# A change to a kernel

A Trainium2 kernel in Tile. Each change is traced through the code before it is run; then its result is given, and at the end why.

## The reference

~~~python
import jax, jax.numpy as jnp
from jax import lax
import numpy as np
D_MODEL = 1024
BATCH = 1
SEQ = 2048
DEPTH = 1
MIX_WIDTH = D_MODEL
HEAD_DIM = 64
ATTN_WIDTH = MIX_WIDTH // 2
ATTN_HEADS = ATTN_WIDTH // HEAD_DIM
SGU_WIDTH = MIX_WIDTH - ATTN_WIDTH
SGU_GROUP_DIM = 64
SGU_GROUPS = SGU_WIDTH // SGU_GROUP_DIM
SGU_CHUNK = 128
DILATED_PATTERNS = ((128, 1), (512, 4), (2048, 16))
BLOCK_Q = 128
ROPE_THETA = 500000.0
ROT_DIM = HEAD_DIM // 4
ROT_HALF = ROT_DIM // 2
D_FF = ((8 * D_MODEL // 3 + 255) // 256) * 256
IN_PROJ_WIDTH = 3 * ATTN_WIDTH + 2 * SGU_WIDTH
RMS_EPS = 1e-6
LN_EPS = 1e-5
kernel_name = "hymba_dilated_attn_gmlp_sandwich_block"
def rms_norm(x, gain):
    xf = x.astype(jnp.float32)
    y = xf * lax.rsqrt(jnp.mean(xf * xf, axis=-1, keepdims=True) + RMS_EPS)
    return (y * gain.astype(jnp.float32)).astype(x.dtype)
def layer_norm(x, gain, bias):
    xf = x.astype(jnp.float32)
    mu = jnp.mean(xf, axis=-1, keepdims=True)
    xc = xf - mu
    y = xc * lax.rsqrt(jnp.mean(xc * xc, axis=-1, keepdims=True) + LN_EPS)
    return (y * gain.astype(jnp.float32) + bias.astype(jnp.float32)).astype(x.dtype)
def partial_rotary(x, positions):
    inv_freq = ROPE_THETA ** (-jnp.arange(0, ROT_DIM, 2, dtype=jnp.float32) / ROT_DIM)
    ang = positions.astype(jnp.float32)[:, :, None, None] * inv_freq
    cos, sin = jnp.cos(ang), jnp.sin(ang)
    xf = x.astype(jnp.float32)
    x1 = xf[..., :ROT_HALF]
    x2 = xf[..., ROT_HALF:ROT_DIM]
    out = jnp.concatenate([x1 * cos - x2 * sin, x2 * cos + x1 * sin, xf[..., ROT_DIM:]], axis=-1)
    return out.astype(x.dtype)
def dilated_window_attention(q, k, v, window, dilation):
    B, H, S, Dh = q.shape
    L = S // dilation
    W = window // dilation
    nblk = -(-L // BLOCK_Q)
    Lp = nblk * BLOCK_Q
    def strided(t):
        return t.reshape(B, H, L, dilation, Dh).transpose(0, 1, 3, 2, 4)
    qs, ks, vs = strided(q), strided(k), strided(v)
    qs = jnp.pad(qs, ((0, 0), (0, 0), (0, 0), (0, Lp - L), (0, 0)))
    kv_pad = ((0, 0), (0, 0), (0, 0), (W, Lp - L), (0, 0))
    kp = jnp.pad(ks, kv_pad)
    vp = jnp.pad(vs, kv_pad)
    blk = jnp.arange(nblk)[:, None]
    col = jnp.arange(BLOCK_Q + W)[None, :]
    idx = blk * BLOCK_Q + col
    kb = kp[:, :, :, idx]
    vb = vp[:, :, :, idx]
    qb = qs.reshape(B, H, dilation, nblk, BLOCK_Q, Dh)
    scale = 1.0 / np.sqrt(HEAD_DIM)
    s = jnp.einsum('bhrnqd,bhrnkd->bhrnqk', qb, kb,
                   preferred_element_type=jnp.float32) * scale
    row = jnp.arange(BLOCK_Q)[:, None]
    dist = row + W - jnp.arange(BLOCK_Q + W)[None, :]
    key_pos = jnp.arange(nblk)[:, None, None] * BLOCK_Q + jnp.arange(BLOCK_Q + W)[None, None, :] - W
    mask = (dist >= 0)[None] & (dist <= W)[None] & (key_pos >= 0)
    s = jnp.where(mask, s, jnp.finfo(jnp.float32).min)
    m = jnp.max(s, axis=-1, keepdims=True)
    p = jnp.exp(s - m)
    denom = jnp.sum(p, axis=-1, keepdims=True)
    o = jnp.einsum('bhrnqk,bhrnkd->bhrnqd', p, vb.astype(jnp.float32)) / denom
    lse = (m + jnp.log(denom))[..., 0]
    o = o.reshape(B, H, dilation, Lp, Dh)[:, :, :, :L]
    lse = lse.reshape(B, H, dilation, Lp)[:, :, :, :L]
    o = o.transpose(0, 1, 3, 2, 4).reshape(B, H, S, Dh)
    lse = lse.transpose(0, 1, 3, 2).reshape(B, H, S)
    return o, lse
def dilated_mixture_attention(q, k, v):
    outs, lses = [], []
    for window, dilation in DILATED_PATTERNS:
        o, lse = dilated_window_attention(q, k, v, window, dilation)
        outs.append(o)
        lses.append(lse)
    wts = jax.nn.softmax(jnp.stack(lses, axis=0), axis=0)
    o = jnp.sum(wts[..., None] * jnp.stack(outs, axis=0), axis=0)
    return o.astype(q.dtype)
def spatial_gating(u, v, ln_gain, ln_bias, w_spatial, b_spatial):
    B, S, _ = u.shape
    u = jax.nn.gelu(u, approximate=False)
    v = layer_norm(jax.nn.gelu(v, approximate=False), ln_gain, ln_bias)
    vc = v.reshape(B, S // SGU_CHUNK, SGU_CHUNK, SGU_GROUPS, SGU_GROUP_DIM)
    causal = jnp.tril(jnp.ones((SGU_CHUNK, SGU_CHUNK), dtype=bool))
    w = jnp.where(causal[None], w_spatial, 0.0).astype(v.dtype)
    mixed = jnp.einsum('gij,bnjgc->bnigc', w, vc) + b_spatial.T[:, :, None].astype(v.dtype)
    return u * mixed.reshape(B, S, SGU_WIDTH)
def setup_inputs(seed: int = 0) -> dict:
    key = jax.random.key(seed)
    ks = jax.random.split(key, 20)
    f32 = jnp.float32
    def nrm(k, shape, scale):
        return jax.random.normal(k, shape, f32) * scale
    def gain(k, width):
        return 1.0 + 0.05 * jax.random.normal(k, (DEPTH, width), f32)
    x = jax.random.normal(ks[0], (BATCH, SEQ, D_MODEL), f32)
    offsets = jax.random.randint(ks[1], (BATCH, 1), 0, 4096, dtype=jnp.int32)
    positions = (jnp.arange(SEQ, dtype=jnp.int32)[None, :] + offsets).astype(jnp.int32)
    return {
        "x": x,
        "positions": positions,
        "pre_mix_norm": gain(ks[2], D_MODEL),
        "w_in": nrm(ks[3], (DEPTH, D_MODEL, IN_PROJ_WIDTH), D_MODEL ** -0.5),
        "sgu_ln_gain": gain(ks[4], SGU_WIDTH),
        "sgu_ln_bias": nrm(ks[5], (DEPTH, SGU_WIDTH), 0.02),
        "sgu_w_spatial": nrm(ks[6], (DEPTH, SGU_GROUPS, SGU_CHUNK, SGU_CHUNK), 0.5 * SGU_CHUNK ** -0.5),
        "sgu_b_spatial": 1.0 + nrm(ks[7], (DEPTH, SGU_GROUPS, SGU_CHUNK), 0.1),
        "attn_out_norm": gain(ks[8], ATTN_WIDTH),
        "sgu_out_norm": gain(ks[9], SGU_WIDTH),
        "w_out": nrm(ks[10], (DEPTH, MIX_WIDTH, D_MODEL), MIX_WIDTH ** -0.5),
        "post_mix_norm": gain(ks[11], D_MODEL),
        "pre_ffn_norm": gain(ks[12], D_MODEL),
        "w_gate": nrm(ks[13], (DEPTH, D_MODEL, D_FF), D_MODEL ** -0.5),
        "w_up": nrm(ks[14], (DEPTH, D_MODEL, D_FF), D_MODEL ** -0.5),
        "w_down": nrm(ks[15], (DEPTH, D_FF, D_MODEL), D_FF ** -0.5),
        "post_ffn_norm": gain(ks[16], D_MODEL),
    }
def reference(x, positions, pre_mix_norm, w_in, sgu_ln_gain, sgu_ln_bias, sgu_w_spatial,
              sgu_b_spatial, attn_out_norm, sgu_out_norm, w_out, post_mix_norm,
              pre_ffn_norm, w_gate, w_up, w_down, post_ffn_norm):
    B, S, _ = x.shape
    for l in range(DEPTH):
        h = rms_norm(x, pre_mix_norm[l])
        proj = h @ w_in[l]
        q, k, v_a, u, v_s = jnp.split(
            proj, [ATTN_WIDTH, 2 * ATTN_WIDTH, 3 * ATTN_WIDTH, 3 * ATTN_WIDTH + SGU_WIDTH], axis=-1)
        q = partial_rotary(q.reshape(B, S, ATTN_HEADS, HEAD_DIM), positions).transpose(0, 2, 1, 3)
        k = partial_rotary(k.reshape(B, S, ATTN_HEADS, HEAD_DIM), positions).transpose(0, 2, 1, 3)
        v_a = v_a.reshape(B, S, ATTN_HEADS, HEAD_DIM).transpose(0, 2, 1, 3)
        attn = dilated_mixture_attention(q, k, v_a)
        attn = attn.transpose(0, 2, 1, 3).reshape(B, S, ATTN_WIDTH)
        sgu = spatial_gating(u, v_s, sgu_ln_gain[l], sgu_ln_bias[l],
                             sgu_w_spatial[l], sgu_b_spatial[l])
        mixed = jnp.concatenate([rms_norm(attn, attn_out_norm[l]),
                                 rms_norm(sgu, sgu_out_norm[l])], axis=-1)
        y = mixed @ w_out[l]
        x = x + rms_norm(y, post_mix_norm[l])
        h = rms_norm(x, pre_ffn_norm[l])
        f = (jax.nn.silu(h @ w_gate[l]) * (h @ w_up[l])) @ w_down[l]
        x = x + rms_norm(f, post_ffn_norm[l])
    return x
_drawn_inputs = setup_inputs
def setup_inputs(seed=0):
    import zlib
    import numpy as np
    out = dict(_drawn_inputs(seed))
    spreads = {}
    factors = {'sgu_ln_gain': 6.077, 'sgu_ln_bias': 32.533}
    for name, (base, spread) in spreads.items():
        noise = np.random.default_rng([zlib.crc32(name.encode()), seed]).standard_normal(out[name].shape)
        drawn = base * np.exp(spread * noise) if base else spread * noise
        out[name] = __import__('jax').numpy.asarray(drawn.astype(out[name].dtype))
    for name, factor in factors.items():
        out[name] = (out[name] * factor).astype(out[name].dtype)
    return out
~~~

## The kernel

This version passes the check below. Parts that the changes do not touch are left out, as marked.

~~~python
from contextlib import ExitStack
from itertools import islice
import numpy as np
import concourse.bass as bass
import concourse.tile as tile
from concourse import mybir
from concourse.masks import make_identity
F32 = mybir.dt.float32
F32R = mybir.dt.float32r
I32 = mybir.dt.int32
AF = mybir.ActivationFunctionType
ALU = mybir.AluOpType
PSUM = bass.MemoryType.PSUM
DRAM = bass.MemoryType.DRAM
P = 128
SEQ = 2048
DM = 1024
NM = 4
TB = 512
NH = 8
HD = 64
DFF = 2816
NFF = DFF // P
NG = NFF // 2
PROD = (1, 2, 5, 6, 3, 7, 4)
KT = DM // P
NEG = -1.0e30
RMS_EPS = 1e-6
# ... lines 29 to 32 left out
    for _ in range(n):
# ... lines 34 to 57 left out
W_RAW = 3
HP_W = 1000
HP_E = 1000
HP_Q = 200
HP_O = 100
HP_P = -20
WARM = 24
W_KEPT = 10
SU_AT = 1
XR = 1
# ... lines 68 to 82 stand in the diff
C_TRIL = 1152
C_FREQ = 1280
C_W = 1281
class Body:
    def __init__(self, tc, ctx, t):
        self.tc, self.nc, self.ctx, self.t = tc, tc.nc, ctx, t
        self.const = ctx.enter_context(tc.tile_pool(name="const", bufs=1))
        self.dram = ctx.enter_context(tc.tile_pool(name="scr", bufs=1, space=DRAM))
        self.early = ExitStack()
        self.psd = self.early.enter_context(tc.tile_pool(name="psd", bufs=4, space=PSUM))
        self.psq = self.early.enter_context(tc.tile_pool(name="psq", bufs=2, space=PSUM))
        self.psv = self.early.enter_context(tc.tile_pool(name="psv", bufs=2, space=PSUM))
        self.tiny = ctx.enter_context(tc.tile_pool(name="tiny", bufs=1))
        self.wp = self.early.enter_context(tc.tile_pool(name="wp", bufs=1))
        d = self.dram
        self.kT = [[d.tile([512, TB], F32, name=f"kT{m}_{s}") for s in range(2)] for m in range(NM)]
        self.qT = [[d.tile([512, TB], F32, name=f"qT{m}_{s}") for s in range(2)] for m in range(NM)]
        self.vD = [d.tile([NH, TB, P], F32, name=f"vD{m}") for m in range(NM)]
        self.wc = [[[d.tile([P, 512], F32, name=f"wc{c}_{k}_{s}") for s in range(2)] for k in range(KT)]
                   for c in range(5)]
        self.seen = [False] * 5
        self.h = [None] * NM
# ... lines 105 to 113 stand in the diff
        self.hD = d.tile([KT, 2, P, TB], F32, name="hD")
        self.rA = [d.tile([2 * TB], F32, name=f"rA{x}") for x in range(2)]
    def dma(self, out, in_):
        if out.dtype == F32R:
            out = out.bitcast(F32)
        if in_.dtype == F32R:
            in_ = in_.bitcast(F32)
        self.nc.sync.dma_start(out, in_)
    def rstd(self, ss, n, inv_n, eps, name, parts=P):
        v = self.nc.vector
        a = self.tiny.tile([parts, n], F32, name=name + "_a", tag="rs_a", bufs=2, padded_shape=[P, 32])
        y = self.tiny.tile([parts, n], F32, name=name + "_y", tag="rs_y", bufs=5, padded_shape=[P, 32])
        w = self.tiny.tile([parts, n], F32, name=name + "_w", tag="rs_w", bufs=2, padded_shape=[P, 32])
        v.tensor_scalar(a, ss, inv_n, eps, ALU.mult, ALU.add)
        v.tensor_scalar(y.bitcast(I32), a.bitcast(I32), 1, None, ALU.logical_shift_right)
        v.tensor_scalar(y.bitcast(I32), y.bitcast(I32), -1, 0x5F3759DF, ALU.mult, ALU.add)
        for _ in range(3):
            v.scalar_tensor_tensor(w, y, -0.5, y, ALU.mult, ALU.mult)
            v.tensor_tensor(w, w, a, ALU.mult)
            v.scalar_tensor_tensor(y, w, 1.5, y, ALU.add, ALU.mult)
        return y
    def wtile(self, src, perm=False, shape=None, save=None, pool=None, bufs=None):
        nc = self.nc
        pool, bufs = (pool, bufs) if pool else (self.wp, W_SPL)
        raw = self.wp.tile([P, 512], F32, name="w_raw", tag="w_raw", bufs=W_RAW)
        hi = pool.tile([P, 512], F32R, name="w_hi", tag="w_hi", bufs=bufs)
        lo = pool.tile([P, 512], F32R, name="w_lo", tag="w_lo", bufs=bufs)
        dst = raw if shape is None else raw.rearrange("p (a b) -> p a b", a=shape)
# ... lines 142 to 162 left out
    def group(self, nk, load, mms, evac, tail=2):
        nc = self.nc
        banks = [self.psd.tile([P, 512], F32, name="d", tag="d") for _ in range(4)]
        def emit(k, w, b):
            ops = mms(k, w, b)
            for j, (lhsT, rhs) in enumerate(ops):
                nc.tensor.matmul(banks[b], lhsT, rhs, start=(k == 0 and j == 0),
                                 stop=(k == nk - 1 and j == len(ops) - 1))
        for k in range(nk - tail):
            w = load(k)
            for b in range(4):
                emit(k, w, b)
            yield
        ws = [load(k) for k in range(nk - tail, nk)]
        for b in range(4):
            for k in range(nk - tail, nk):
                emit(k, ws[k - nk + tail], b)
            with self.tc.high_priority(HP_E):
                evac(b, banks[b])
            yield
# ... lines 183 to 188 left out
    def setup_gains(self):
        nc, t, c, pool = self.nc, self.t, self.const, self.su_pool
        self.gT = c.tile([P, 40], F32, name="gT")
# ... lines 192 to 196 left out
        ps = self.psq.tile([P, 512], F32, name="qk", tag="qk")
# ... lines 198 to 212 left out
        for scale, nparts in ((2048.0, 4), (1.0, 3)):
# ... lines 214 to 226 left out
        for src, dst in ((s, self.sinD), (c, self.cosD)):
# ... lines 228 to 236 left out
        for half in range(2):
# ... lines 238 to 247 left out
    def prep(self, src, pool, tag, gcol, hi, lo, r=None, first=False):
        nc = self.nc
        def load(n):
            xs[n] = pool.tile([P, 4, 512], F32, name="xs", tag=tag[0], bufs=tag[1])
            for j in range(4):
                self.dma(xs[n][:, j, :], src[j * P:(j + 1) * P, 512 * n:512 * n + 512])
                yield
        xs = [None, None]
        if r is None:
            ss = self.tiny.tile([P, 2, 4], F32, name="ss", tag="ss", bufs=4)
            if first:
                drain(load(0), load(1))
# ... lines 260 to 285 left out
    def stats(self, m, pool):
        nc = self.nc
        ss = self.tiny.tile([P, 2, 4], F32, name="ss", tag="ss", bufs=4)
        for n in range(2):
            for j in range(4):
                xr = pool.tile([P, 512], F32, name="xst", tag="xst", bufs=2)
# ... lines 292 to 296 left out
        self.r0[m] = self.tiny.tile([P, 4], F32, name="r0", tag="r0", bufs=2)
# ... lines 298 to 304 left out
    def ip_load2(self, c, pool):
# ... lines 306 to 308 left out
        def load(k):
            kept[k] = self.wtile(w_in[k, :, c * 512:(c + 1) * 512], perm=c < 2, pool=pool, bufs=W_KEPT)
            return kept[k]
# ... lines 312 to 319 left out
    def ip_start(self, m, pool, first=False):
        hh, hl = self.ip_tiles(m, pool)
        yield from self.prep(self.t["x"][0, m * TB:(m + 1) * TB], self.ip, ("big", 4), 0, hh, hl, self.r0[m], first)
# ... lines 323 to 327 left out
    def ip_again(self, m):
        h = self.ip_tiles(m, self.ip)
        for k in range(KT):
            for i in range(2):
                self.dma(h[i][k], self.hD[k, i])
            yield
# ... lines 334 to 339 left out
    def feat(self, m):
        hh, hl = self.h[m]
        def mms(k, w, b):
            s = slice(b * P, (b + 1) * P)
            return ((w[0][:, s], hh[k]), (w[0][:, s], hl[k]), (w[1][:, s], hh[k]))
        return mms
    def rotary(self, m, pool, tabs, n=1):
        rows = slice(m * TB, (m + 1) * TB)
        cs = pool.tile([P, TB], F32, name="cs", tag="cs", bufs=n)
        sn = pool.tile([P, TB], F32, name="sn", tag="sn", bufs=n)
        for half in range(2):
# ... lines 351 to 353 left out
    def ip_kq(self, m, sec, load, tabs):
        nc, pool, v = self.nc, self.ip, self.nc.vector
        scr = (self.qT, self.kT)[sec][m]
        def evac(b, ps):
            cs, sn = tabs[m]
            oh = pool.tile([P, TB], F32R, name="io", tag="io", bufs=4)
            ol = pool.tile([P, TB], F32R, name="io", tag="io", bufs=4)
            ohv, olv, src = self.s4(oh), self.s4(ol), self.i4(ps)
            if b == 0:
                u = pool.tile([P, TB], F32, name="rot", tag="io", bufs=4)
                w = pool.tile([P, TB], F32, name="rot", tag="io", bufs=4)
                v.scalar_tensor_tensor(u[0:64], ps[64:128], -1.0, sn[64:128], ALU.mult, ALU.mult)
                v.tensor_tensor(u[64:128], ps[0:64], sn[0:64], ALU.mult)
                v.tensor_tensor(w, ps, cs, ALU.mult)
                v.tensor_tensor(w, w, u, ALU.add)
                src = self.i4(w)
            nc.scalar.copy(ohv, src)
            v.tensor_tensor(olv, src, ohv.bitcast(F32), ALU.subtract)
            self.dma(scr[0][b * P:(b + 1) * P, :], oh)
            self.dma(scr[1][b * P:(b + 1) * P, :], ol)
        yield from self.group(KT, load, self.feat(m), evac)
    def ip_v(self, m, load):
        nc, pool, v = self.nc, self.ip, self.nc.vector
        def evac(b, ps):
            pv = ps.rearrange("p (h e d) -> p h e d", h=4, e=2)
            for e in range(2):
                vo = pool.tile([P, 4, 2, HD], F32R, name="io", tag="io", bufs=4)
                nc.scalar.copy(vo[:, :, e, :], pv[:, :, e, :])
                v.tensor_tensor(vo[:, :, 1 - e, :], pv[:, :, e, :], vo[:, :, e, :].bitcast(F32), ALU.subtract)
                self.dma(self.vD[m][e::2, b * P:(b + 1) * P, :].rearrange("h p d -> p h d"),
                         vo.rearrange("p h s d -> p h (s d)"))
        yield from self.group(KT, load, self.tok(m), evac)
    def ip_qkv(self, m):
        tabs = {}
        self.rotary(m, self.ip, tabs)
        yield from self.ip_kq(m, 1, self.ip_load(1), tabs)
        yield from self.ip_kq(m, 0, self.ip_load(0), tabs)
        yield from self.ip_v(m, self.ip_load(2))
    def ip_su(self, m):
# ... lines 393 to 421 left out
    def ip_gate(self, m):
# ... lines 423 to 425 left out
        ws = pool.tile([P, 2, 8, P], F32R, name="ws", tag="big", bufs=4)
        self.dma(ws, self.wsD)
        for _ in range(GATE_LAG):
# ... lines 429 to 450 left out
        for _ in range(GATE_LAG):
# ... lines 452 to 470 left out
    def stacks(self, x, h):
        nc, pool = self.nc, self.ap
        nkm = 2 * (x + 1)
        def rows(scr):
# ... lines 475 to 477 left out
        ks = [pool.tile([P, TB], F32R, name="ks", tag="ks", bufs=4) for _ in range(nkm)]
# ... lines 479 to 551 left out
    def scores(self, x, h, st):
        nc, v, pool = self.nc, self.nc.vector, self.ap
        ks, k1, nf, qs, ql = self.stacks(x, h)
# ... lines 555 to 563 left out
        for r in range(4):
            for pr in range(x + 1):
                us = []
                for m in (2 * pr, 2 * pr + 1) if pr < x else (2 * pr + 1, 2 * pr):
                    last = m == 2 * x + 1
# ... lines 569 to 631 left out
    def mix(self, x, h, st, pair):
# ... lines 633 to 644 left out
        if h % 2 == 0:
            pair["at"] = pool.tile([P, 1024], F32, name="at", tag="at", bufs=1)
            pair["un"] = pool.tile([P, 1024], F32, name="un2", tag="un2", bufs=1)
            pair["rb"] = pool.tile([P, 1024], F32, name="rb", tag="rb", bufs=1)
        at, un2, rb = pair["at"], pair["un"], pair["rb"]
        seen = set()
        cnt = 0
        for phase in range(2):
# ... lines 653 to 662 left out
            last = {b: len(outs) - 1 - outs[::-1].index(b) for b in (0, 1)}
            cnt = 0
            todo = []
# ... lines 666 to 733 left out
        self.to_row(red[0:32], dd, "dn")
        self.dma(rb[A], dd.partition_broadcast(64))
        if h % 2 == 1:
            for mm in range(2):
                c = slice(512 * mm, 512 * mm + 512)
                v.tensor_tensor(at[:, c], at[:, c], un2[:, c], ALU.add)
                t3 = at[:, c].rearrange("p (i r) -> p r i", r=4)
                v.tensor_tensor(t3, t3, rb.rearrange("p (r m i) -> p r m i", r=4, m=2)[:, :, mm, :], ALU.mult)
                self.dma(self.aT[2 * x + mm][h // 2], at[:, c])
            if h == 1:
                nc.scalar.activation(self.ssq[x], at, AF.Square)
            else:
                nc.scalar.activation(un2, at, AF.Square)
                v.tensor_tensor(self.ssq[x], self.ssq[x], un2, ALU.add)
        yield
    def attn_norm(self, x):
        red = self.lanes(self.ssq[x], ALU.add, "an")
# ... lines 751 to 757 stand in the diff
        grow = []
        for n in range(2):
# ... lines 760 to 766 stand in the diff
            if i < 8:
# ... lines 768 to 773 stand in the diff
                v.tensor_tensor(y[n][:, b, :], ps, grow[n], ALU.mult)
            yield from self.group(n_k, lambda k, n=n: load(k, n), ops, evac)
        for i in range(XR):
            fetch(i)
# ... lines 778 to 802 stand in the diff
                    self.dma(raw, self.aT[m][kt])
                    v.tensor_tensor(raw, raw, rb, ALU.mult)
                    g = self.gT[:, 8 + kt:9 + kt]
                    nc.scalar.activation(ah[kt], raw, AF.Copy, scale=g)
                    v.scalar_tensor_tensor(al[kt], raw, g, ah[kt].bitcast(F32), ALU.mult, ALU.subtract)
                else:
                    self.dma(raw, self.sT[m][kt - 4])
                    nc.scalar.copy(ah[kt], raw)
                    v.tensor_tensor(al[kt], raw, ah[kt].bitcast(F32), ALU.subtract)
        w_out = t["w_out"][0].rearrange("(k p) c -> k p c", p=P)
        def ops(k, w, b):
            s = slice(b * P, (b + 1) * P)
            k = order[k]
# ... lines 816 to 822 stand in the diff
        lo = self.fw.tile([P, 512], F32R, name="wl", tag="wl", bufs=F_SPL)
        hv, lv = hi, lo
        if len(src.shape) == 3:
            hv, lv = (t.rearrange("p (a b) -> p a b", a=src.shape[1]) for t in (hi, lo))
        with self.tc.high_priority(HP_W):
            nc.scalar.copy(hv, src)
            nc.vector.tensor_tensor(lv, src, hv.bitcast(F32), ALU.subtract)
        return hi, lo
    def gain_b(self, i, ps, slot, b=None):
        nc, v, q = self.nc, self.nc.vector, self.nc.gpsimd
        A, B, D, E = (slot(n) for n in range(4))
        with self.tc.high_priority(HP_E):
            if i == 1:
                nc.scalar.copy(A, ps)
            elif i == 2:
                v.tensor_tensor(E, ps, A, ALU.add)
            elif i == 5:
                nc.scalar.copy(B, ps)
            elif i in (6, 4):
                v.tensor_tensor(A, ps, A, ALU.add)
            elif i == 3:
                v.tensor_tensor(D, ps, A, ALU.add)
                q.tensor_tensor(D, D, B, ALU.add)
# ... lines 846 to 854 stand in the diff
        self.th = th
        def keep(i, kt, src):
            hi = self.hp.tile([P, TB], F32R, name="th", tag="th", bufs=28)
            lo = self.hp.tile([P, TB], F32R, name="tl", tag="tl", bufs=28)
# ... lines 859 to 878 stand in the diff
            keep(2, kt, b21)
            keep(3, kt, b22)
            yield
            q.tensor_tensor(b11, b12, b11, ALU.subtract)
            q.tensor_tensor(b12, b22, b12, ALU.subtract)
            q.tensor_tensor(b22, b22, b11, ALU.subtract)
            q.tensor_tensor(b21, b21, b22, ALU.subtract)
            keep(5, kt, b11)
            keep(7, kt, b12)
            yield
# ... lines 889 to 906 stand in the diff
                with self.tc.high_priority(HP_W):
                    q.tensor_tensor(s1, a21, a22, ALU.add)
                    q.tensor_tensor(s2, s1, a11, ALU.subtract)
                    q.tensor_tensor(s4, a12, s2, ALU.subtract)
                    q.tensor_tensor(s3, a11, a21, ALU.subtract)
                left = {1: a11, 2: a12, 3: s4, 4: a22, 5: s1, 6: s2, 7: s3}
                slots = [pool.tile([P, TB], F32, name="fs", tag="fs", bufs=F_OUT) for _ in range(4)]
                for i in PROD:
                    hi, lo = self.split(left[i])
                    ps = self.psf.tile([P, 512], F32, name="d", tag="d", bufs=6)
                    for k in range(4):
                        c = slice(k * P, k * P + P)
                        h, l = self.th[i][k]
                        for n, (a, b) in enumerate(((hi, h), (hi, l), (lo, h))):
                            nc.tensor.matmul(ps, a[:, c], b, start=(k == 0 and n == 0), stop=(k == 3 and n == 2))
# ... lines 922 to 927 stand in the diff
            a12, a22, a21, a11 = both[1]
            s1, s2, s4 = (pool.tile([P, TB], F32, name="fc", tag="fc", bufs=F_CMB) for _ in range(3))
            q.tensor_tensor(s1, a21, a22, ALU.add)
            q.tensor_tensor(s2, s1, a11, ALU.subtract)
# ... lines 932 to 951 stand in the diff
        grow = pool.tile([P, 2, 512], F32, name="gr", tag="gr", bufs=1)
        self.dma(grow.rearrange("p n c -> p (n c)"), t["post_ffn_norm"][0].partition_broadcast(P))
        ss = self.tiny.tile([P, 2, 2, 4], F32, name="ssf", tag="ssf", bufs=2)
        right = {1: lambda k: wd[2 * k, :, 0:512], 2: lambda k: wd[2 * k + 1, :, 0:512],
# ... lines 956 to 972 stand in the diff
        def evac(i, b, ps):
            self.gain_b(i, ps, lambda n: slots[n][:, b, :])
            if i not in done:
                return
# ... lines 977 to 984 stand in the diff
        def finish(blk):
            v.tensor_tensor(ss[:, blk, 0, :], ss[:, blk, 0, :], ss[:, blk, 1, :], ALU.add)
            r = self.rstd(ss[:, blk, 0, :], 4, 1.0 / DM, RMS_EPS, "po")
            rows(blk, range(4), lambda j: r[:, j:j + 1])
        for i in PROD:
            banks = [self.psf.tile([P, 512], F32, name="d", tag="d", bufs=6) for _ in range(4)]
            def mm(b, k, w):
                s = slice(b * P, (b + 1) * P)
                for n, (a, c) in enumerate(((w[0], w[2]), (w[0], w[3]), (w[1], w[2]))):
                    nc.tensor.matmul(banks[b], a[:, s], c, start=(k == 0 and n == 0), stop=(k == NG - 1 and n == 2))
            for k in range(NG - 2):
                w = load(i, k)
                for b in range(4):
                    mm(b, k, w)
                yield
            tail = [load(i, k) for k in (NG - 2, NG - 1)]
            for b in range(4):
                for n, w in enumerate(tail):
                    mm(b, NG - 2 + n, w)
                evac(i, b, banks[b])
# ... lines 1005 to 1012 stand in the diff
    live = {0: a, 1: b}
    while live:
        if 1 not in live or (0 in live and ia * nb <= ib * na):
            w = 0
        else:
            w = 1
        try:
            next(live[w])
        except StopIteration:
            del live[w]
        if w == 0:
            ia += 1
        else:
            ib += 1
        yield
def drain(*gens):
    for g in gens:
        for _ in g:
            pass
def chain(*gens):
    for g in gens:
        yield from g
# ... lines 1035 to 1037 left out
def merge(a, na, b, nb):
    drain(_merge(a, na, b, nb))
def build(tc, t):
    with ExitStack() as ctx:
        b = Body(tc, ctx, t)
        b.junk = b.const.tile([P, 512], mybir.dt.bfloat16, name="junk")
        ipx = ExitStack()
        ip = ipx.enter_context(tc.tile_pool(name="ip", bufs=1, side="left"))
        b.ip = ip
        with tc.tile_pool(name="sp", bufs=1, side="right") as sp:
            with tc.tile_pool(name="su", bufs=1) as su:
                b.setup(su)
                drain(b.ip_start(0, sp, True))
# ... lines 1051 to 1058 left out
                drain(_merge(g, 10 - SU_AT, chain(islice(p, 8), call(b.rotary, 0, sp, tabs, 2), p), 17))
            with tc.tile_pool(name="su2", bufs=1) as su:
                b.spatial(su)
            b.rotary(1, sp, tabs, 2)
            drain(_merge(chain(b.ip_kq(1, 1, w[1][1], tabs), *(b.ip_kq(m, 0, w[0][m], tabs) for m in range(2)),
                               *(b.ip_v(m, w[2][m]) for m in range(2))), 50, chain(b.ip_keep(0), b.stats(2, sp), b.stats(3, sp)),
                         36))
        atx = ExitStack()
        at = atx.enter_context(tc.tile_pool(name="at", bufs=1, side="right"))
# ... lines 1068 to 1071 left out
        def heads(x):
            st, pair = {}, {}
            yield from b.scores(x, 0, st)
            for h in range(NH):
                ahead = b.scores(x, h + 1, st) if h + 1 < NH else iter(())
                for step in b.mix(x, h, st, pair):
                    yield
                    if step:
                        next(ahead, None)
                        yield
# ... lines 1082 to 1126 stand in the diff
def kernel(**inputs):
    import concourse.bacc as _bacc
    from concourse.bass_utils import run_bass_kernel_spmd as _run
    nc = _bacc.Bacc("TRN2", target_bir_lowering=False, num_devices=1)
    arrays, args = {}, {}
    for name in _INS:
        a = np.ascontiguousarray(inputs[name])
        arrays[f"in_{name}"] = a
        args[name] = nc.dram_tensor(f"in_{name}", a.shape, mybir.dt.from_np(a.dtype), kind="ExternalInput").ap()
    c = shape_constants()
    arrays["consts"] = c
    args["consts"] = nc.dram_tensor("consts", c.shape, F32, kind="ExternalInput").ap()
    args["out"] = nc.dram_tensor("out", (1, SEQ, DM), F32, kind="ExternalOutput").ap()
# ... lines 1140 to 1143 left out
~~~

## The check

Each version is built for the chip and then run in the instruction-level simulator with its race detector on. The run must end, and the outputs must be finite and agree with the reference within bounds. A version can fail by a data race, a semaphore race, a deadlock, NaN or inf, wrong values, a read of memory that it has not written, or a refusal by the build. The simulator fills memory that was never written with NaN and refuses most reads of bytes that still belong to an earlier tile. Tile gives a tile its slot at its first write; tiles of one tag take their slots in the order in which the code first writes them, while other ready work may be reordered; a deadlock over slots is found when the kernel is built.

## Change 1, to the kernel above

~~~diff
--- before.py
+++ after.py
@@ -68,15 +68,15 @@
 PV_LAG = 1
 GATE_LAG = 1
 PV_BUF = 3
+R1 = 1.2
+R2 = 1.1
+W_SPL = 4
+ST_AT = 12
 F_SPL = 4
-F_RAW = 5
+F_RAW = 4
 F_SUM = 6
 F_OUT = 10
 F_CMB = 4
-H_SPLIT = 0.55
-R1 = 1.2
-R2 = 1.1
-W_SPL = 4
 C_S4A = 0
 C_S4B = 512
 C_P1 = 896
@@ -105,9 +105,10 @@
         self.su = {}
         self.r0 = [None] * NM
         self.r1 = [None] * NM
-        self.fS = [[[d.tile([P, TB], F32, name=f"fS{x}_{i}_{g}") for g in range(NG)] for i in range(8)]
-                   for x in range(2)]
+        self.fD = [d.tile([NFF, P, TB], F32, name=f"fD{m}") for m in range(2)]
+        self.fS = [[d.tile([P, TB], F32, name=f"fS{i}_{g}") for g in range(NG)] for i in range(8)]
         self.tS = [[d.tile([P, TB], F32, name=f"tS{i}_{g}") for g in range(NG)] for i in range(8)]
+        self.rR = [d.tile([TB], F32, name=f"rR{m}") for m in range(NM)]
         self.aT = [d.tile([4, P, TB], F32, name=f"aT{m}") for m in range(NM)]
         self.sT = [d.tile([4, P, TB], F32, name=f"sT{m}") for m in range(NM)]
         self.x1 = [d.tile([TB, DM], F32, name=f"x1_{m}") for m in range(NM)]
@@ -751,7 +752,10 @@
         r = self.rstd(red[0:32], 32, 1.0 / 512, RMS_EPS, "an", parts=32)
         self.to_row(r, self.rA[x], "an")
         yield
-    def out_rows(self, m, n_k, load, ops, res, gain, dst):
+    def ff_pools(self, pool, apool):
+        self.fp = pool
+        self.fa = apool
+    def out_rows(self, m, n_k, load, ops, res, gain, dst, keep):
         nc, v, pool = self.nc, self.nc.vector, self.fp
         y = [pool.tile([P, 4, 512], F32, name="y", tag="y", bufs=2) for _ in range(2)]
         ss = self.tiny.tile([P, 2, 4], F32, name="ssy", tag="ssy", bufs=3)
@@ -760,7 +764,8 @@
             g = pool.tile([P, 512], F32, name="grow", tag="grow", bufs=1)
             self.dma(g, self.t[gain][0, 512 * n:512 * n + 512].partition_broadcast(P))
             grow.append(g)
-        sk = self.tiny.tile([P, 2, 4], F32, name="ssk", tag="ssk", bufs=3)
+        if keep:
+            sk = self.tiny.tile([P, 2, 4], F32, name="ssk", tag="ssk", bufs=3)
         xs = {}
         todo = [(n, j) for n in range(2) for j in range(4)]
         def fetch(i):
@@ -768,6 +773,14 @@
                 n, j = todo[i]
                 xs[i] = pool.tile([P, 512], F32, name="xr", tag="xr", bufs=XR)
                 self.dma(xs[i], res[j * P:(j + 1) * P, 512 * n:512 * n + 512])
+        def row(i, r):
+            n, j = todo[i]
+            yj = y[n][:, j, :]
+            v.scalar_tensor_tensor(yj, yj, r, xs[i], ALU.mult, ALU.add)
+            self.dma(dst[j * P:(j + 1) * P, 512 * n:512 * n + 512], yj)
+            if keep:
+                nc.scalar.activation(self.junk, yj, AF.Square, accum_out=sk[:, n, j:j + 1])
+            fetch(i + XR)
         for n in range(2):
             def evac(b, ps, n=n):
                 nc.scalar.activation(self.junk, ps, AF.Square, accum_out=ss[:, n, b:b + 1])
@@ -778,25 +791,25 @@
         v.tensor_tensor(ss[:, 0, :], ss[:, 0, :], ss[:, 1, :], ALU.add)
         r = self.rstd(ss[:, 0, :], 4, 1.0 / DM, RMS_EPS, "po")
         for i, (n, j) in enumerate(todo):
-            yj = y[n][:, j, :]
-            v.scalar_tensor_tensor(yj, yj, r[:, j:j + 1], xs[i], ALU.mult, ALU.add)
-            self.dma(dst[j * P:(j + 1) * P, 512 * n:512 * n + 512], yj)
-            nc.scalar.activation(self.junk, yj, AF.Square, accum_out=sk[:, n, j:j + 1])
-            fetch(i + XR)
-        v.tensor_tensor(sk[:, 0, :], sk[:, 0, :], sk[:, 1, :], ALU.add)
-        r1 = self.rstd(sk[:, 0, :], 4, 1.0 / DM, RMS_EPS, "pk")
-        self.r1[m] = self.tiny.tile([P, 4], F32, name="r1", tag="r1", bufs=NM)
-        v.tensor_copy(self.r1[m], r1)
+            row(i, r[:, j:j + 1])
+        if keep:
+            v.tensor_tensor(sk[:, 0, :], sk[:, 0, :], sk[:, 1, :], ALU.add)
+            r1 = self.rstd(sk[:, 0, :], 4, 1.0 / DM, RMS_EPS, "pk")
+            if m >= 2:
+                self.dma(self.rR[m].rearrange("(j p) -> p j", p=P), r1)
+            else:
+                self.r1[m] = self.tiny.tile([P, 4], F32, name="r1", tag="r1", bufs=2)
+                v.tensor_copy(self.r1[m], r1)
         yield
     def out_proj(self, m):
         nc, t, v, pool = self.nc, self.t, self.nc.vector, self.fp
-        ah = [pool.tile([P, TB], F32R, name="ah", tag="ah", bufs=KT) for _ in range(KT)]
-        al = [pool.tile([P, TB], F32R, name="al", tag="al", bufs=KT) for _ in range(KT)]
-        rb = pool.tile([P, TB], F32, name="rbw", tag="tmp", bufs=3)
+        ah = [self.fa.tile([P, TB], F32R, name="ah", tag="ah", bufs=KT) for _ in range(KT)]
+        al = [self.fa.tile([P, TB], F32R, name="al", tag="al", bufs=KT) for _ in range(KT)]
+        rb = pool.tile([P, TB], F32, name="rbw", tag="tmp", bufs=4)
         order = [4, 5, 6, 7, 0, 1, 2, 3]
         with self.tc.high_priority(HP_O):
             for kt in order:
-                raw = pool.tile([P, TB], F32, name="araw", tag="tmp", bufs=3)
+                raw = pool.tile([P, TB], F32, name="araw", tag="tmp", bufs=4)
                 if kt < 4:
                     if kt == 0:
                         self.dma(rb, self.rA[m // 2][(m % 2) * TB:(m % 2 + 1) * TB].partition_broadcast(P))
@@ -816,7 +829,64 @@
             return ((ah[k][:, s], w[0]), (ah[k][:, s], w[1]), (al[k][:, s], w[0]))
         rows = slice(m * TB, (m + 1) * TB)
         yield from self.out_rows(m, KT, lambda k, n: self.wtile(w_out[order[k], :, 512 * n:512 * n + 512]), ops,
-                                 t["x"][0, rows], "post_mix_norm", self.x1[m])
+                                 t["x"][0, rows], "post_mix_norm", self.x1[m], True)
+    def ffn_prep(self, m):
+        pool = self.fp
+        ah = [self.fa.tile([P, TB], F32R, name="ah", tag="ah", bufs=KT) for _ in range(KT)]
+        al = [self.fa.tile([P, TB], F32R, name="al", tag="al", bufs=KT) for _ in range(KT)]
+        self.act = ah, al
+        yield from self.prep(self.x1[m], self.fa, ("xs", 1), 16, ah, al, self.r1[m])
+    def ffn_up(self, m):
+        nc, t, v, pool = self.nc, self.t, self.nc.vector, self.fp
+        ah, al = self.act
+        wg = t["w_gate"][0].rearrange("(k p) c -> p k c", p=P)
+        wu = t["w_up"][0].rearrange("(k p) c -> p k c", p=P)
+        self.f = [None] * NFF, [None] * NFF
+        for g in range(NFF // 2):
+            cols = slice(256 * g, 256 * g + 256)
+            def load(k):
+                ks = slice(2 * k, 2 * k + 2)
+                return (self.wtile(wg[:, ks, cols], shape=2), self.wtile(wu[:, ks, cols], shape=2))
+            def feat(k, w, b):
+                wh, wl = w[b // 2]
+                out = []
+                for kk in range(2):
+                    s = slice(256 * kk + 128 * (b % 2), 256 * kk + 128 * (b % 2) + 128)
+                    kt = 2 * k + kk
+                    out += [(wh[:, s], ah[kt]), (wh[:, s], al[kt]), (wl[:, s], ah[kt])]
+                return out
+            hold = {}
+            def evac(b, ps, g=g, hold=hold):
+                if b < 2:
+                    s = pool.tile([P, TB], F32, name="sil", tag="tmp", bufs=4)
+                    nc.scalar.activation(s, ps, AF.Silu)
+                    hold[b] = s
+                else:
+                    s = hold[b - 2]
+                    v.tensor_tensor(s, ps, s, ALU.mult)
+                    ff = 2 * g + b % 2
+                    self.dma(self.fD[m][ff], s)
+            yield from self.group(KT // 2, load, feat, evac, tail=1)
+    def fsplit(self, ff, s, pool, nb):
+        fh, fl = self.f
+        fh[ff] = pool.tile([P, TB], F32R, name="fh", tag="fh", bufs=nb)
+        fl[ff] = pool.tile([P, TB], F32R, name="fl", tag="fl", bufs=nb)
+        self.nc.scalar.copy(fh[ff], s)
+        self.nc.vector.tensor_tensor(fl[ff], s, fh[ff].bitcast(F32), ALU.subtract)
+    def ffn_down(self, m):
+        t, pool = self.t, self.fp
+        wd = t["w_down"][0].rearrange("(k p) c -> k p c", p=P)
+        fh, fl = self.f
+        def load_d(k, n):
+            s = pool.tile([P, TB], F32, name="araw", tag="tmp", bufs=4)
+            self.dma(s, self.fD[m][k])
+            self.fsplit(k, s, pool, 2)
+            return self.wtile(wd[k, :, 512 * n:512 * n + 512]) + (fh[k], fl[k])
+        def ops(k, w, b):
+            s = slice(b * P, (b + 1) * P)
+            return ((w[2][:, s], w[0]), (w[2][:, s], w[1]), (w[3][:, s], w[0]))
+        rows = slice(m * TB, (m + 1) * TB)
+        yield from self.out_rows(m, NFF, load_d, ops, self.x1[m], "post_ffn_norm", t["out"][0, rows], False)
     def split(self, src):
         nc = self.nc
         hi = self.fw.tile([P, 512], F32R, name="wh", tag="wh", bufs=F_SPL)
@@ -846,9 +916,9 @@
             else:
                 v.tensor_tensor(A, ps, A, ALU.add)
                 q.tensor_tensor(B, B, A, ALU.add)
-    def ffn_pools(self, hp, fw, psf):
+    def st_pools(self, hp, fw, psf):
         self.hp, self.fw, self.psf = hp, fw, psf
-    def ffn_prep(self, x, pool):
+    def st_prep(self, pool):
         nc, v, q = self.nc, self.nc.vector, self.nc.gpsimd
         names = (1, 2, 3, 4, 5, 6, 7)
         th = {i: [None] * 4 for i in names}
@@ -859,20 +929,22 @@
             nc.scalar.copy(hi, src)
             v.tensor_tensor(lo, src, hi.bitcast(F32), ALU.subtract)
             th[i][kt] = hi, lo
+        rr = [pool.tile([P, TB], F32, name="rr", tag="rr", bufs=2) for _ in range(2)]
+        for blk in range(2):
+            self.dma(rr[blk], self.rR[2 + blk].partition_broadcast(P))
         for kt in range(4):
             qd = pool.tile([P, 4, TB], F32, name="qd", tag="qd", bufs=1)
             for blk in range(2):
-                m = 2 * x + blk
                 for half in range(2):
-                    xs = pool.tile([P, 4, P], F32, name="xs", tag="xs", bufs=1)
+                    xs = pool.tile([P, 4, P], F32, name="xs", tag="xs", bufs=2)
                     c = (4 * half + kt) * P
-                    self.dma(xs, self.x1[m].rearrange("(j p) c -> p j c", p=P)[:, :, c:c + P])
+                    self.dma(xs, self.x1[2 + blk].rearrange("(j p) c -> p j c", p=P)[:, :, c:c + P])
                     ps = self.psq.tile([P, 512], F32, name="qk", tag="qk")
                     for j in range(4):
-                        v.tensor_scalar(xs[:, j], xs[:, j], self.r1[m][:, j:j + 1], None, ALU.mult)
                         nc.tensor.transpose(ps[:, j * P:(j + 1) * P], xs[:, j, :], self.ident)
                     g = 16 + 4 * half + kt
-                    nc.scalar.activation(qd[:, 2 * half + blk, :], ps, AF.Copy, scale=self.gT[:, g:g + 1])
+                    v.scalar_tensor_tensor(qd[:, 2 * half + blk, :], ps, self.gT[:, g:g + 1], rr[blk], ALU.mult,
+                                           ALU.mult)
                     yield
             b11, b12, b21, b22 = (qd[:, i, :] for i in range(4))
             keep(1, kt, b11)
@@ -889,18 +961,19 @@
             keep(6, kt, b22)
             keep(4, kt, b21)
             yield
-    def ffn_up(self, x, pool):
+    def st_up(self, pool):
         nc, t, v, q = self.nc, self.t, self.nc.vector, self.nc.gpsimd
         ws = [t[n][0].rearrange("(k p) c -> p k c", p=P) for n in ("w_gate", "w_up")]
-        wd = t["w_down"][0].rearrange("(k p) c -> k p c", p=P)
-        def raw(shape):
-            return self.fw.tile(shape, F32, name="raw", tag="raw", bufs=F_RAW, padded_shape=[P, 1024])
         for g in range(NG):
             both = []
-            for w in ws:
+            wr = pool.tile([P, 2, 1024], F32, name="wd", tag="wd", bufs=1)
+            self.dma(wr, t["w_down"][0, 256 * g:256 * g + 256].rearrange("(k p) c -> p k c", p=P))
+            for n, w in enumerate(ws):
                 r = []
                 for j in range(2):
-                    r.append(raw([P, 1024]).rearrange("p (k c) -> p k c", k=4))
+                    r.append((self.fw.tile([P, 1024], F32, name="raw", tag="raw", bufs=F_RAW) if n == 0 else
+                              pool.tile([P, 1024], F32, name="rau", tag="rau", bufs=2)).rearrange(
+                                  "p (k c) -> p k c", k=4))
                     self.dma(r[j], w[:, 4 * j:4 * j + 4, 256 * g:256 * g + 256])
                 a11, a12, a21, a22 = (r[j][:, :, P * i:P * i + P] for i in range(2) for j in range(2))
                 s1, s2, s3, s4 = (pool.tile([P, 4, P], F32, name="ss", tag="ss", bufs=F_SUM) for _ in range(4))
@@ -922,6 +995,14 @@
                     self.gain_b(i, ps, lambda n: slots[n])
                     yield
                 both.append(slots)
+                if n == 0:
+                    b11, b12, b21, b22 = (wr[:, i, 512 * j:512 * j + 512] for i in range(2) for j in range(2))
+                    v.tensor_tensor(b11, b12, b11, ALU.subtract)
+                    v.tensor_tensor(b12, b22, b12, ALU.subtract)
+                    v.tensor_tensor(b22, b22, b11, ALU.subtract)
+                    v.tensor_tensor(b21, b21, b22, ALU.subtract)
+                    for i, b in ((5, b11), (7, b12), (6, b22), (4, b21)):
+                        self.dma(self.tS[i][g], b)
             for gt, up in zip(*both):
                 nc.scalar.activation(gt, gt, AF.Silu)
                 v.tensor_tensor(up, gt, up, ALU.mult)
@@ -932,20 +1013,9 @@
             q.tensor_tensor(s4, a12, s2, ALU.subtract)
             q.tensor_tensor(a21, a11, a21, ALU.subtract)
             for i, a in ((1, a11), (2, a12), (5, s1), (6, s2), (3, s4), (7, a21), (4, a22)):
-                self.dma(self.fS[x][i][g], a)
-            if x == 0:
-                r0, r1 = raw([P, 1024]), raw([P, 1024])
-                self.dma(r0, wd[2 * g])
-                self.dma(r1, wd[2 * g + 1])
-                b11, b12, b21, b22 = r0[:, 0:512], r0[:, 512:1024], r1[:, 0:512], r1[:, 512:1024]
-                q.tensor_tensor(b11, b12, b11, ALU.subtract)
-                q.tensor_tensor(b12, b22, b12, ALU.subtract)
-                q.tensor_tensor(b22, b22, b11, ALU.subtract)
-                q.tensor_tensor(b21, b21, b22, ALU.subtract)
-                for i, b in ((5, b11), (7, b12), (6, b22), (4, b21)):
-                    self.dma(self.tS[i][g], b)
+                self.dma(self.fS[i][g], a)
             yield
-    def ffn_down(self, x, pool, last):
+    def st_down(self, pool):
         nc, t, v, q = self.nc, self.t, self.nc.vector, self.nc.gpsimd
         wd = t["w_down"][0].rearrange("(k p) c -> k p c", p=P)
         slots = [pool.tile([P, 4, 512], F32, name="sl", tag="sl", bufs=4) for _ in range(4)]
@@ -956,17 +1026,17 @@
                  3: lambda k: wd[2 * k + 1, :, 512:1024]}
         def load(i, k):
             r = self.fw.tile([P, 2, 512], F32, name="raw", tag="raw", bufs=F_RAW)
-            self.dma(r[:, 0], self.fS[x][i][k])
+            self.dma(r[:, 0], self.fS[i][k])
             self.dma(r[:, 1], right[i](k) if i in right else self.tS[i][k])
             return self.split(r[:, 0]) + self.split(r[:, 1])
         ends = {0: (1, 0), 1: (1, 1), 2: (0, 1), 3: (0, 0)}
         done = {2: 3, 3: 2, 7: 1, 4: 0}
         def rows(blk, js, r):
-            dst = t["out"][0, (2 * x + blk) * TB:(2 * x + blk + 1) * TB]
+            dst = t["out"][0, (2 + blk) * TB:(3 + blk) * TB]
             for j in js:
                 for n in range(2):
-                    xr = pool.tile([P, 512], F32, name="xr", tag="xr", bufs=4 if last else 1)
-                    self.dma(xr, self.x1[2 * x + blk][j * P:(j + 1) * P, 512 * n:512 * n + 512])
+                    xr = pool.tile([P, 512], F32, name="xr", tag="xr", bufs=4)
+                    self.dma(xr, self.x1[2 + blk][j * P:(j + 1) * P, 512 * n:512 * n + 512])
                     yj = slots[[s for s in ends if ends[s] == (blk, n)][0]][:, j, :]
                     v.scalar_tensor_tensor(yj, yj, r(j), xr, ALU.mult, ALU.add)
                     self.dma(dst[j * P:(j + 1) * P, 512 * n:512 * n + 512], yj)
@@ -977,8 +1047,8 @@
             blk, n = ends[done[i]]
             c = slots[done[i]][:, b, :]
             nc.scalar.activation(self.junk, c, AF.Square, accum_out=ss[:, blk, n, b:b + 1])
-            q.tensor_tensor(c, c, grow[:, n, :], ALU.mult)
-            if i == 4 and last:
+            (v if i == 4 else q).tensor_tensor(c, c, grow[:, n, :], ALU.mult)
+            if i == 4:
                 v.tensor_tensor(ss[:, 1, 0, b:b + 1], ss[:, 1, 0, b:b + 1], ss[:, 1, 1, b:b + 1], ALU.add)
                 r = self.rstd(ss[:, 1, 0, b:b + 1], 1, 1.0 / DM, RMS_EPS, "po")
                 rows(1, (b,), lambda j: r)
@@ -1005,8 +1075,6 @@
                 yield
             if i == 3:
                 finish(0)
-        if not last:
-            finish(1)
         yield
 def _merge(a, na, b, nb):
     ia = ib = 0
@@ -1082,45 +1150,38 @@
                 for _ in ahead:
                     yield
             yield from b.attn_norm(x)
-        L = GATE_LAG + 4
-        def su(m, nxt=None):
-            yield from b.ip_su(m)
-            g = b.ip_gate(m)
-            yield from islice(g, L)
-            if nxt is None:
-                yield from g
-            else:
-                yield from _merge(b.ip_start(nxt, ip), 16, g, L)
-        w0 = chain(su(1, 2), b.ip_qkv(2), su(2, 3), b.ip_qkv(3))
-        merge(w0, 2 * (20 + L + 20 + 30), heads(0), 175 * R1)
-        h1 = heads(1)
-        n1 = 8 * 29 + 1
-        drain(_merge(chain(su(3), b.ip_again(0), su(0)), 2 * (20 + 2 * L) + 8, islice(h1, int(n1 * H_SPLIT)),
-                     int(n1 * H_SPLIT)))
+        G = 8 + 2 * GATE_LAG
+        g0 = b.ip_gate(0)
+        w1 = chain(b.ip_su(1), b.ip_again(0), _merge(b.ip_su(0), 10, b.ip_gate(1), G), islice(g0, GATE_LAG + 4),
+                   _merge(b.ip_start(2, ip), 16, g0, GATE_LAG + 4), b.ip_su(2),
+                   _merge(b.ip_qkv(2), 30, b.ip_gate(2), 2 * G), b.ip_start(3, ip), b.ip_su(3),
+                   _merge(b.ip_qkv(3), 30, b.ip_gate(3), 2 * G))
+        merge(w1, 4 * 50 + 24 + 4 * G, heads(0), 175 * R1)
         ipx.close()
-        opx = ExitStack()
-        b.fp = opx.enter_context(tc.tile_pool(name="op", bufs=1, side="left"))
-        merge(chain(b.out_proj(0), b.out_proj(1)), 42, h1, n1 - int(n1 * H_SPLIT))
+        ffx, fax = ExitStack(), ExitStack()
+        ff = ffx.enter_context(tc.tile_pool(name="ff", bufs=1, side="left"))
+        fa = fax.enter_context(tc.tile_pool(name="fa", bufs=1, side="left"))
+        b.ff_pools(ff, fa)
+        merge(chain(b.out_proj(0), b.out_proj(1), b.ffn_prep(0), b.ffn_up(0),
+                    _merge(b.ffn_down(0), 49, b.ffn_prep(1), 12), b.ffn_up(1)), 269, heads(1), (8 * 29 + 1) * R2)
         atx.close()
+        drain(b.out_proj(2), b.out_proj(3))
+        fax.close()
         hp = ctx.enter_context(tc.tile_pool(name="hp", bufs=1, side="right"))
-        b.ffn_pools(hp, None, None)
+        b.st_pools(hp, None, None)
         with tc.tile_pool(name="pp", bufs=1, side="right") as pp:
-            merge(chain(b.out_proj(2), b.out_proj(3)), 42, b.ffn_prep(0, pp), 28)
-        opx.close()
+            d1 = b.ffn_down(1)
+            drain(islice(d1, ST_AT))
+            merge(d1, 49 - ST_AT, b.st_prep(pp), 28)
+        ffx.close()
         b.early.close()
         fw = ctx.enter_context(tc.tile_pool(name="fw", bufs=1, side="left"))
         psf = ctx.enter_context(tc.tile_pool(name="psf", bufs=1, space=PSUM))
-        b.psq = ctx.enter_context(tc.tile_pool(name="psq2", bufs=2, space=PSUM))
-        b.ffn_pools(hp, fw, psf)
-        for x in range(2):
-            with tc.tile_pool(name="up", bufs=1, side="left") as up:
-                drain(b.ffn_up(x, up))
-            with tc.tile_pool(name="dn", bufs=1, side="left") as dn:
-                if x == 0:
-                    with tc.tile_pool(name="pp", bufs=1, side="right") as pp:
-                        merge(b.ffn_down(0, dn, False), 92, b.ffn_prep(1, pp), 28)
-                else:
-                    drain(b.ffn_down(1, dn, True))
+        b.st_pools(hp, fw, psf)
+        with tc.tile_pool(name="up", bufs=1, side="left") as up:
+            drain(b.st_up(up))
+        with tc.tile_pool(name="dn", bufs=1, side="left") as dn:
+            drain(b.st_down(dn))
 _INS = ["x", "positions", "pre_mix_norm", "w_in", "sgu_ln_gain", "sgu_ln_bias", "sgu_w_spatial", "sgu_b_spatial",
         "attn_out_norm", "sgu_out_norm", "w_out", "post_mix_norm", "pre_ffn_norm", "w_gate", "w_up", "w_down",
         "post_ffn_norm"]
~~~

### Trace

1. Hunks in order.
- Constants: `F_RAW` 5 to 4, `ST_AT = 12`, `H_SPLIT` removed.
- DRAM scratch: new `fD[2]` of [22,128,512], `fS` loses its `x` index, new `rR[4]` of [512].
- `ff_pools`; `out_rows` gains `keep`; `sk` (tag ssk) only under `keep`; row work moves into `row`; r1 goes to `rR[m]` for m>=2, else tag r1 with bufs 2.
- `out_proj`: ah/al move to pool `fa`; tag tmp 3 to 4.
- New plain `ffn_prep`, `ffn_up`, `fsplit`, `ffn_down`: tags ah, al, xs (`fa`), tmp, fh, fl (`ff`), PSUM tag d, DRAM `fD`.
- `st_prep`: tag rr, xs bufs 2, the scale moves after the transpose, on VectorE.
- `st_up`: tags wd, rau; `tS` built on VectorE in place.
- `st_down`: blocks 2 and 3 only; xr bufs 4; gain multiply on `v` for i==4.
- `build`: new generator order, pools ff, fa, hp, pp; psq2 removed.

2. Plain `ffn_up` indices. `wg[:, ks, cols]` is [128,2,256], written to `raw` viewed with a=2, so column 256*kk+c holds k-tile 2k+kk. For k=0, b=1: slices 128:256 (kt 0) and 384:512 (kt 1), gate features 256g+128 onward. b=2,3 take `w[1]`, the up weights. At g=10, cols 2560:2816, ff 20 and 21, inside NFF=22. `start` falls on k=0,j=0 and `stop` on k=3,j=5, one tile per bank. b=2 pairs with `hold[0]`, ff=2g. This equals silu(gate)*up.

3. Weight slots. With `tail=1` one `load` holds two w_hi and two w_lo of W_SPL=4. In `ffn_down`, `tail=2` loads k=20,21 before any tail matmul: two fh, two fl of bufs 2, two w_hi of 4. The slots of k=18,19 are read only by earlier matmuls, so both tail tiles get slots.

4. Tag tmp, 4 slots. `out_proj` creates `rb` first but writes it at kt 0; afterwards rb plus one raw are live. `ffn_up` holds two `sil` tiles, freed by the DMA to `fD`. `load_d` frees `s` after `fsplit`. These generators run in a chain; `prep` uses `fa` tag xs. At most two or three are live.

5. Can ah/al (8 slots each) deadlock? Order of users: out_proj(0), out_proj(1), ffn_prep(0), ffn_prep(1), out_proj(2), out_proj(3). ffn_prep(1) merges with ffn_down(0), which reads fh/fl and not ah; the ffn_up(0) matmuls that release the set are earlier in the code. ffn_up(1) reads `self.act` after the merge ends, so it gets block 1. out_proj(2) writes after ffn_up(1)'s readers. No cycle forms.

6. `prep` with `("xs", 1)`: two `xs[n]` tiles share one slot. With `r` given the preload `drain(load(0), load(1))` is skipped. The lines that consume xs are left out, so whether half 0 is read before half 1 is loaded is not visible.

7. Tag r1, bufs 2: only m=0,1 allocate, two tiles for two slots. For m>=2 `r1` [128,4] goes to `rR[m]` as "(j p) -> p j": element 128j+p is row p of row-tile j. The last dimension steps 128 elements; the Trainium skill, DMA: Bandwidth & Descriptors, says a strided last dimension becomes one descriptor per element. That is 512 descriptors, 32 per engine, far under 65,535, and each element is named once. The rule describes cost; whether the builder accepts the pattern is not printed.

8. `st_prep` reads `rR[2]`, `rR[3]` and `x1[2]`, `x1[3]`; `drain(b.out_proj(2), b.out_proj(3))` writes all four earlier with `keep` True, and Tile tracks these pool tiles. After the transpose, column 128j+p of `ps` is token 128j+p, the layout of `rr[blk]`. The result is x·gain[feature]·rstd[token], gain column 16+4*half+kt as before. The instruction has one PSUM tensor input, one SBUF tensor input and an SBUF scalar, all starting at partition 0; the Trainium skill, PSUM — Partial Sum Buffer, allows VectorE one PSUM tensor input. `psq` is still open, since `b.early.close()` follows the merge.

9. `fD` flow. ffn_up(0) writes fD[0][0..21], ffn_down(0) reads each twice (n=0,1). `self.f` is reset by ffn_up(1) before `d1 = b.ffn_down(1)` starts, and `fsplit` fills the entry just before use. `ops` gives lhsT f[:, token slice], rhs the weight tile: tokens on partitions, as `out_rows` needs. Yield count: 20+4 per group, two groups, plus one, is 49, matching the constant. `r` is used and `sk` untouched with `keep` False. Output rows 0:512 and 512:1024 come from here, 1024:2048 from `st_down`.

10. Producer order in `build`. w1 runs ip_su and ip_gate for 1, 0, 2, 3 and ip_qkv for 2, 3, all before heads(1). ip_again(0) precedes ip_su(0). heads(0) ends with `attn_norm(0)` before out_proj(0) reads `rA[0]`; out_proj(2) follows heads(1). ip_gate(1) now overlaps ip_su(0), and ip_gate(2) overlaps ip_qkv(2); their tags big and io are in lines left out, so liveness there cannot be counted. G=10; `islice(g0, 5)` then the rest with ip_start(2) repeats the old split. ip_su(2) before ip_qkv(2) both read `self.h[2]`, set by ip_start(2).

11. `st_up`. `wr[p,k,:]` is row 256g+128k+p, equal to wd[2g+k]; b11..b22 are the old r0/r1 halves, and the four subtractions keep their order. Both inputs start at partition 0. The four `tS` stores read `wr`; the next g waits on them for the single wd slot, and they depend on nothing later. Tag raw: 2 tiles per g of 4; rau: 2 of 2, released after product 4 reads `a22`. Tag fs stays 8 live of 10. All `tS[4..7][0..10]` and `fS[1..7]` are written before `st_down`.

12. `st_down`. Block 0 finishes at i==3, after `done` 2 (slot 3, (0,0)) and 3 (slot 2, (0,1)). Block 1: i==7 gives (1,1), i==4 gives (1,0) and then `rows(1,(b,))`. The removed `finish(1)` served only x=0. The multiply on `v` follows the Square read of `c`, ordered by Tile.

13. SBUF per partition, KiB. ff: y 16, grow 2, xr 2, tmp 8, fh+fl 8 = 36. fa: 32+8 = 40. wp: 6+16 = 22. With `at` open the old `op` was 58 and the new is 76; the `at` total is left out, so the sum cannot be formed. Later: hp 112, pp 8+4+4 = 16, ff 36, wp 22 = 186, against 112+10+58+22 = 202 before. Up phase: fw 16+16, up 8+8+12+20+8 = 56, hp 112: 200 against the earlier 188. Remaining: junk 1, consts 1281×4 = 5,124 bytes if held whole, gT 160 bytes, ident 0.5, tiny about 2.6; near 209.3 in that case, below it otherwise. The Trainium skill, SBUF — State Buffer, gives about 208 usable. The const layout is left out; the earlier 202 phase carried the same const and tiny, so 200 fits. Down phase: 112+32+32+4+8 = 188.

14. PSUM: psd 4, psq 2, psv 2 until `early` closes, then psf 6 of 8.

15. Weighing. No printed line shows a certain fault. Open risks, in order met: the strided `rR` store or the extra 18 KiB beside `at` at build, and slot cycles in hidden lines (xs with one slot, big/io overlaps). The riskiest new access is `self.rR[2 + blk].partition_broadcast(P)`, closed by `self.dma(self.rR[m].rearrange("(j p) -> p j", p=P), r1)` in the earlier drain. The forecast is a pass, with a build refusal as the next most likely outcome.

Verdict before the run: it passes the check (chance of passing: 57 in 100).

### Result

The version produced NaN or inf.

~~~text
NonfiniteError: tS5_0_320 has 65536 nan elements, 100%
~~~

## Trying a fix

The message says that all 65536 elements of `tS5_0`, a DRAM tile of 128 x 512, are NaN: product 5's right operand for g=0 was never written. Its only store is under `if n == 0:` in `st_up`, and `n` is meant to be the index from `for n, w in enumerate(ws):`. Before that test the matmul loop `for n, (a, b) in enumerate(((hi, h), (hi, l), (lo, h))):` binds the same name and leaves it at 2. The test is thus false for both weights at every g, and `st_down` loads unwritten memory. The change set this off by naming its outer index `n`. A repair can keep the outer index intact up to the test. Renaming the inner index does that for every later use; the other printed loops over `n` read no overwritten index.

~~~diff
--- before.py
+++ after.py
@@ -991,6 +991,6 @@
                         c = slice(k * P, k * P + P)
                         h, l = self.th[i][k]
-                        for n, (a, b) in enumerate(((hi, h), (hi, l), (lo, h))):
-                            nc.tensor.matmul(ps, a[:, c], b, start=(k == 0 and n == 0), stop=(k == 3 and n == 2))
+                        for o, (a, b) in enumerate(((hi, h), (hi, l), (lo, h))):
+                            nc.tensor.matmul(ps, a[:, c], b, start=(k == 0 and o == 0), stop=(k == 3 and o == 2))
                     self.gain_b(i, ps, lambda n: slots[n])
                     yield
~~~

With `n` still 0 after the first weight's products, all four `tS` tiles are stored for each g before `st_down` reads them. The matmul flags keep their values and no tile is added. The single `wd` slot now has readers, but its next load waits only on earlier subtractions and stores, so no slot cycle forms. What remains is a wrong value or race in `st_down`, which the NaN could have hidden; the printed arithmetic matches the old one, so a pass is likely. Chance of passing: 88 in 100.

The patched version passed the check.

The run confirms the renaming: with the index of the matmul loop called `o`, the check passes; the patched version was not run on a chip. The patch cures the fault. It adds no order beyond what the restored stores need and gives up no part of the change. The printed lines show no other place to mend. The pass covers the change as a whole, and no run tested its other hunks alone.

## Why change 1 failed

The rule is one of Python: a `for` statement opens no scope, so its target is an ordinary name of the enclosing function and keeps its last value after the loop. A `def` or a `lambda` does have its own names, which is why `lambda n: slots[n]` is harmless. The same matmul loop stood in the kernel before the change, where the outer loop was `for w in ws` and the `tS` block was guarded by `x == 0`, so nothing read the rebound name. A chip would be harmed too (not run): products 5, 6, 7 and 4 would use stale DRAM, corrupting output rows 1024 to 2047.

The trace in hindsight. Step 11 went wrong: "All `tS[4..7][0..10]` and `fS[1..7]` are written before `st_down`." It checked the slices of `wr`, the order of the subtractions and the wd slot, but assumed that the guarded block runs. The claim holds for `fS` only. "The four `tS` stores read `wr`" is false as well: in the failing version no such store is emitted, so `wr` has no reader and the next g has no store to wait on. The raw/rau choice in that step is right, since `n` is read there before the inner loop. Step 15's "No printed line shows a certain fault" falls with step 11. The risks it listed, space, the strided `rR` store and slot cycles in hidden lines, stand in the patched version unchanged and did not stop it.

To carry over. When a change adds a loop index and tests it late in the loop body, search the lines in between for any statement of the same function that rebinds the name, such as a nested `for` or an assignment. For scratch written under such a guard, confirm with real values that the guard is true for each tile before that tile is first read.
